# A change to a kernel

A Trainium2 kernel in Tile. Each change is traced through the code before it is run; then its result is given, and at the end why.

## The inputs

From the reference program:

~~~python
D_MODEL = 1024
BATCH = 1
SEQ = 256
DEPTH = 1
MIX_WIDTH = D_MODEL
MLA_WIDTH = MIX_WIDTH // 2
RET_WIDTH = MIX_WIDTH - MLA_WIDTH
MLA_HEADS = 4
MLA_NOPE_DIM = 128
MLA_ROPE_DIM = 64
MLA_QK_DIM = MLA_NOPE_DIM + MLA_ROPE_DIM
MLA_V_DIM = MLA_WIDTH // MLA_HEADS
MLA_Q_RANK = 256
MLA_KV_RANK = 128
Q_BLOCK = 128
RET_HEADS = 4
RET_HEAD_DIM = RET_WIDTH // RET_HEADS
RET_CHUNK = 128
MEM_TOKENS = 256
CROSS_HEADS = 4
CROSS_HEAD_DIM = D_MODEL // CROSS_HEADS
N_GROUPS = 4
EXPERTS_PER_GROUP = 8
N_EXPERTS = N_GROUPS * EXPERTS_PER_GROUP
TOP_K = 2
EXPERT_FF = 256
ROPE_BASE = 10000.0
EPS = 1e-6
NEG_INF = -1e30
IN_SPLITS = (MLA_Q_RANK, MLA_KV_RANK, MLA_ROPE_DIM, RET_WIDTH, RET_WIDTH, RET_WIDTH, RET_WIDTH)
IN_COLS = sum(IN_SPLITS)
DEPTH_2 = 2
HEAD_DIM = 64
FOX_HEADS = 8
FOX_WIDTH = FOX_HEADS * HEAD_DIM
POOL_GROUPS = 4
POOL_WINDOWS = (2, 4, 8, 16)
POOL_WIDTH = D_MODEL - FOX_WIDTH
POOL_GROUP_DIM = POOL_WIDTH // POOL_GROUPS
RWKV_HEADS = D_MODEL // HEAD_DIM
def setup_inputs(seed=0):
    out = dict(first_inputs(seed))
    for name, value in second_inputs(seed + 1).items():
        if name != "x":
            out[name + "_2"] = value
    return out
def setup_inputs(seed=0):
    import zlib
    import numpy as np
    out = dict(_drawn_inputs(seed))
    spreads = {}
    factors = {'mla_q_norm_g': 7.082,
     'mla_kv_norm_g': 8.0,
     'mla_q_qk_g': 8.0,
     'mla_k_qk_g': 8.0,
     'ret_gn_g': 13.815,
     'cross_norm_g': 8.0,
     'mem_norm_g': 4.01,
     'cross_q_qk_g': 4.271,
     'cross_k_qk_g': 4.673,
     'hy_f_bias_2': 21.808,
     'hy_q_gain_2': 118.944,
     'hy_k_gain_2': 123.4,
     'rw_k_k_2': 200.0,
     'rw_ln_b_2': 200.0,
     'moe_norm_g': 8.0,
     'router_b_group': 8.0,
     'router_b_expert': 8.0,
     'ffn_norm_2': 3.246,
     'hy_pool_scale_2': 33.063,
     'rw_w0_2': 3.654,
     'rw_w1_2': 8.0,
     'rw_w2_2': 8.0,
     'rw_a0_2': 2.776,
     'rw_a1_2': 3.354,
     'rw_a2_2': 3.321,
     'rw_k_a_2': 20.662,
     'rw_r_k_2': 2.979,
     'rw_ln_w_2': 44.842}
    for name, (base, spread) in spreads.items():
        noise = np.random.default_rng([zlib.crc32(name.encode()), seed]).standard_normal(out[name].shape)
        drawn = base * np.exp(spread * noise) if base else spread * noise
        out[name] = __import__('jax').numpy.asarray(drawn.astype(out[name].dtype))
    for name, factor in factors.items():
        out[name] = (out[name] * factor).astype(out[name].dtype)
    return out
~~~

## The kernel

This version passes the check below. Parts that the changes do not touch are left out, as marked.

~~~python
import math
from contextlib import ExitStack, contextmanager
from itertools import chain
import numpy as np
import concourse.bass as bass
import concourse.tile as tile
from concourse import mybir
F32 = mybir.dt.float32
F32R = mybir.dt.float32r
I32 = mybir.dt.int32
U32 = mybir.dt.uint32
AF = mybir.ActivationFunctionType
ALU = mybir.AluOpType
AX = mybir.AxisListType
PSUM = bass.MemoryType.PSUM
P = 128
D = 1024
T = 256
NEG = -1e30
EPS = 1e-6
NRAW = 5
# ... lines 22 to 31 stand in the diff
    f32 = np.float32
    i = np.arange(P)
    causal = np.where(i[None, :] <= i[:, None], 0.0, NEG)
    inv = [np.power(10000.0, -np.arange(n, dtype=np.float64) / n).astype(f32) for n in (32, 64)]
    c["base"] = np.concatenate([np.eye(P), causal, np.tile(np.concatenate(inv)[None, :], (P, 1))], axis=1).astype(f32)
    j, t = np.arange(P)[:, None], np.arange(T)[None, :]
    ret = []
    for h in range(4):
        lg = math.log1p(-(2.0 ** (-5 - h)))
        ret.append(np.where(t >= j, np.exp((t - j) * lg) * (128 ** -0.5), 0.0))
# ... lines 42 to 45 left out
    tt = np.arange(T)
# ... lines 47 to 87 left out
def pack(inp):
# ... lines 89 to 92 left out
    g, u, d = (np.asarray(inp[f"expert_w_{n}"])[0] for n in ("gate", "up", "down"))
# ... lines 94 to 102 left out
class Feat:
    def __init__(self, b, nk, tag, bufs, pool=None):
        self.h = []
        for k in range(0, nk, 4):
            n = min(4, nk - k)
            self.h.append(
                [
                    (pool or b.pp).tile([P, n * T], F32R, tag=tag if tag == "k4" else f"{tag}{s}", bufs=bufs or 2, name=b.nm(tag)).rearrange("p (k c) -> p k c", k=n)
                    for s in range(2)
                ]
            )
    def k(self, k, lo=0, hi=T):
        return [self.h[k // 4][s][:, k % 4, lo:hi] for s in range(2)]
    def blk(self, k, n, lo=0, hi=T):
        return [self.h[k // 4][s][:, k % 4 : k % 4 + n, lo:hi] for s in range(2)]
# ... lines 118 to 120 left out
    def k(self, k, lo=0, hi=T):
        return [self.h[k // 4][:, k % 4, s, lo:hi] for s in range(2)]
# ... lines 123 to 126 left out
        self.f, self.k0 = f, k0
    def k(self, k, lo=0, hi=T):
        return self.f.k(self.k0 + k, lo, hi)
class Norm:
# ... lines 131 to 134 left out
    def half(self, c):
        b = self.b
        for i in range(2 * c, 2 * c + 2):
# ... lines 138 to 141 left out
            for k in range(2):
                f1, f2 = self.f.k(2 * i + k)
                src = ps[:, k * T : (k + 1) * T]
# ... lines 145 to 147 left out
        self.last = i_.ins, j_.ins
# ... lines 149 to 164 left out
class Block:
    def __init__(self, ctx, tc, I, C, out, dbg=None, phases="ABCDEFG"):
        self.ctx, self.tc, self.nc, self.I, self.C, self.out = ctx, tc, tc.nc, I, C, out
# ... lines 168 to 170 left out
        self.wp = e(tc.tile_pool(name="wp", bufs=1))
# ... lines 172 to 176 left out
        self.n2, self.n4, self.nf, self.nw, self.sw = 8, 4, 4, 3, 1024
        self.sp = self.side = self.last_split = self.sub = None
        self.held, self.early = {}, {}
# ... lines 180 to 182 left out
        if "A" in phases or "B" in phases:
            with tc.tile_pool(name="pM", bufs=1, reuse_waits="tile") as self.pm:
                if "A" in phases:
                    self.n2, self.nw, self.sw = 6, 4, 512
                    with tc.tile_pool(name="pA", bufs=1, reuse_waits="tile") as self.pp:
                        x = self.phase_a(x, "B" in phases)
                    self.dump("xA", x)
                if "B" in phases:
# ... lines 191 to 195 left out
                    with tc.tile_pool(name="pB", bufs=1, reuse_waits="tile") as self.pp:
# ... lines 197 to 199 left out
        if "C" in phases:
# ... lines 201 to 203 left out
            with tc.tile_pool(name="pC", bufs=1, reuse_waits="tile") as self.pp:
# ... lines 205 to 211 left out
        self.n2, self.nf, self.nw, self.sw = 8, 4, 3, 1024
        for l, (a, b) in enumerate(("DE", "FG")):
            self.ffn_pool = None
            if a in phases:
                with tc.tile_pool(name="p" + a, bufs=1, reuse_waits="tile") as self.pp:
# ... lines 217 to 231 left out
    def right(self, name):
        return self.tc.tile_pool(name=name, bufs=1, side="right", reuse_waits="tile")
    def nm(self, s="t"):
        self.n += 1
        return f"{s}_{self.n}"
    def t(self, shape, tag, bufs=1, dt=F32):
        pool = self.small if shape[-1] * (shape[1] if len(shape) > 2 else 1) <= 32 else self.side or self.pp
        return pool.tile(list(shape), dt, tag=tag, bufs=bufs, name=self.nm(tag))
    def s2(self, n, p=P):
        return self.pp.tile([P, 512], F32, tag="s2", bufs=self.n2, name=self.nm("s2"))[:p, :n]
    def s4(self, n, p=P):
        return self.pp.tile([P, 1024], F32, tag="s4", bufs=self.n4, name=self.nm("s4"))[:p, :n]
    def psa(self, w=512):
        return self.pa.tile([P, 512], F32, tag="acc", name=self.nm("acc"))[:, :w]
    def psb(self, w=512, p=P):
        return self.pb.tile([P, 512], F32, tag="ps", name=self.nm("ps"))[:p, :w]
# ... lines 248 to 253 left out
    def mm(self, out, lhsT, rhs, start, stop):
        return self.nc.tensor.matmul(out, lhsT, rhs, start=start, stop=stop, skip_group_check=True)
    def mm3(self, out, a, b, start, stop):
        self.mm(out, a[0], b[0], start, False)
        self.mm(out, a[0], b[1], False, False)
        self.mm(out, a[1], b[0], False, stop)
    def tr(self, out, in_):
        k = in_.shape[0]
        self.nc.tensor.transpose(out, in_, self.ident[:k, :k])
    def act(self, out, in_, func=AF.Copy, **kw):
        self.nc.scalar.activation(out, in_, func, **kw)
    def tt(self, out, a, b, op):
        self.nc.vector.tensor_tensor(out, a, b, op)
    def stt(self, out, a, s, b, op0=ALU.mult, op1=ALU.mult):
        self.nc.vector.scalar_tensor_tensor(out, a, s, b, op0, op1)
    def ts(self, out, a, s1, s2=None, op0=ALU.mult, op1=None):
# ... lines 270 to 281 left out
    def split(self, src, tag="f", bufs=2):
        shape = list(src.shape)
# ... lines 284 to 291 left out
    def split_to(self, a, b, src, sub=None):
        i = self.nc.scalar.copy(a, src)
        j = (sub or self.nc.vector).tensor_tensor(b, src, a.bitcast(F32), ALU.subtract)
        self.last_split = i.ins, j.ins
    @contextmanager
    def behind(self, *ins):
        with ExitStack() as s:
            for i in ins:
                s.enter_context(self.tc.issue_after(i))
            yield
# ... lines 302 to 305 left out
    def wchunk(self, w, k0, nk, c0, ncol):
        if (k0, nk, c0, ncol) in self.early:
            return self.early.pop((k0, nk, c0, ncol))
        r = self.wp.tile([P, CW], F32, tag="w", bufs=NRAW, name=self.nm("w"))
        r = r[:, : nk * ncol].rearrange("p (k c) -> p k c", k=nk)
        ins = self.nc.sync.dma_start(r, w[k0 * P : (k0 + nk) * P, c0 : c0 + ncol].rearrange("(k p) c -> p k c", p=P))
        if self.ahead < 18:
            with self.behind(ins.ins):
                self.load_experts(1)
        return r
    def wsplit(self, r):
        nk, ncol = r.shape[1], r.shape[2]
        step = max(1, self.sw // ncol)
        out = []
        for k0 in range(0, nk, step):
            n = min(step, nk - k0)
            w = max(self.sw, ncol)
            ab = [
                (self.sp or self.pp).tile([P, w], F32R, tag=f"w{s}", bufs=self.nw, name=self.nm("ws"))[: r.shape[0], : n * ncol].rearrange("p (k c) -> p k c", k=n)
                for s in (1, 2)
            ]
            self.split_to(*ab, r[:, k0 : k0 + n, :], self.sub)
            out += [[ab[0][:, j, :], ab[1][:, j, :]] for j in range(n)]
        return out
    def lin_tm_g(self, f, w, c0, ncol, nk, evac, ts=(0, 1)):
        ps = {t: self.psa(ncol) for t in ts}
        step = min(nk, CW // ncol)
        for k0 in range(0, nk, step):
            kk = min(step, nk - k0)
            w12 = self.held.get((k0, c0)) or self.wsplit(self.wchunk(w, k0, kk, c0, ncol))
            for k in range(kk):
                for t in ts:
                    self.mm3(
                        ps[t],
                        f.k(k0 + k, t * P, (t + 1) * P),
                        w12[k],
                        k0 + k == 0,
                        k0 + k == nk - 1,
                    )
            if k0 + step >= nk:
                for late in [evac(t, ps[t]) for t in ts]:
                    if late:
                        late()
            yield
    def lin_tm(self, *a):
        for _ in self.lin_tm_g(*a):
# ... lines 352 to 355 left out
        for _ in range(n):
# ... lines 357 to 372 left out
        at = 0
# ... lines 374 to 385 left out
    def to_fm(self, src, nk, f, t, k0=0):
# ... lines 387 to 393 left out
    def new_f(self, nk=8, tag="f", bufs=None):
        return Feat(self, nk, tag, bufs or self.nf)
# ... lines 396 to 413 left out
        ps = self.psb(T)
# ... lines 415 to 427 left out
        sq = self.s2(512).rearrange("p (h w) -> p h w", h=H)
# ... lines 429 to 442 left out
        kk = self.s2(2 * n).rearrange("p (t n) -> p t n", t=2)
        self.ts(kk, ang, 1.0 / (2 * math.pi))
        magic = 12582912.0
        self.ts(kk, kk, magic, op0=ALU.add)
        self.ts(kk, kk, magic, op0=ALU.subtract)
# ... lines 448 to 476 left out
    def softmax(self, ps, n, H, scale, diag=None):
# ... lines 478 to 488 left out
        nm = self.t([P, 8], "nmx", 4)[:, :H]
# ... lines 490 to 494 left out
        rc = self.t([P, 8], "rc", 4)[:, :H]
# ... lines 496 to 499 left out
    def phase_a(self, x, with_memory):
        nc, I = self.nc, self.I
        rows = self.vec_b(I["rowA"], 1280, "rowA")
        gq, gkv, gqq, gkk, gg = (rows[:, a:b] for a, b in ((0, 256), (256, 384), (384, 576), (576, 768), (768, 1280)))
        f, rx, _ = self.norm_fm([x[:, 0, :], x[:, 1, :]], self.col["attn_norm_g"])
# ... lines 505 to 507 left out
        W = I["w_in"][0]
# ... lines 509 to 553 left out
        mix = self.mla(cb, fc, gqq, gkk)
# ... lines 555 to 560 left out
    def lin_res(self, f, w, x, after=None, parts=((0, (0, 1), 0), (1, (0, 1), 1))):
# ... lines 562 to 572 left out
        nc, I = self.nc, self.I
        mix = self.new_f()
# ... lines 575 to 645 left out
        fq, fk = FeatView(fc, 0), FeatView(fc, 2)
# ... lines 647 to 683 left out
    def units(self, scores, turn, us, n, after=None):
# ... lines 685 to 707 left out
        ps = self.psb(512)
# ... lines 709 to 746 left out
    def memory(self):
        nc, I = self.nc, self.I
        m = self.pm.tile([P, 2, D], F32, name="mem")
        nc.gpsimd.dma_start(m, I["mem"][0].rearrange("(t p) d -> p t d", p=P))
        rows = self.pm.tile([P, 512], F32, name="rowB")
# ... lines 752 to 755 left out
        W = I["cross_w_kv"][0]
# ... lines 757 to 759 left out
            def k(_, *a):
                return box["f"].k(*a)
# ... lines 762 to 768 left out
        nc, I = self.nc, self.I
        self.fillers(*self.rest)
        self.fill(2)
        f, _, he = self.norm_fm([x[:, 0, :], x[:, 1, :]], self.col["cross_norm_g"], self.po, "o")
# ... lines 773 to 807 left out
    def cross_out(self, o, x, after=None):
# ... lines 809 to 827 left out
    def phase_c(self, x, o, with_next):
        nc, I = self.nc, self.I
# ... lines 830 to 843 left out
        pl = self.psb(72).rearrange("p (t e) -> p t e", t=2)
# ... lines 845 to 873 left out
        s2 = self.t([P, 2], "ssD")
        self.tt(s2, ss[:, :, 0], ss[:, :, 1], ALU.add)
        r = self.rstd(s2, 1.0 / D, EPS, self.small.tile([P, 2], F32, name="rC"))
        lg = self.pp.tile([P, 2, 36], F32, name="lg")
        self.tt(lg, pl, r.unsqueeze(2).broadcast_to([P, 2, 36]), ALU.mult)
        route = self.route(lg, bb, iota)
        A = next(route)
        pp = self.psb(64).rearrange("p (t e) -> p t e", t=2)
# ... lines 882 to 893 left out
        Pm, ins = slots(0)
# ... lines 895 to 904 left out
        for g in range(8):
# ... lines 906 to 972 left out
            if g < 7:
                with self.tc.issue_after(got.ins):
                    Pm, _ = slots(g + 1)
        for n in range(2):
            for t in range(2):
                sl = slice(n * 512, (n + 1) * 512)
# ... lines 979 to 985 left out
    def overflow(self, x, r, gain, over, acc, ow):
        nc = self.nc
        W = self.I["experts"].rearrange("(g n h) p c -> g n h p c", n=12, h=2)
        raw = lambda n: ow[:, :n]
# ... lines 990 to 999 left out
        with self.tc.For_i(0, 8) as g, self.tc.For_i(0, 2) as i, self.tc.For_i(0, 2) as j:
# ... lines 1001 to 1005 left out
            for b in range(2):
                pg, pu = self.psb(T), self.psb(T)
# ... lines 1008 to 1025 left out
    def route(self, lg, bb, iota):
# ... lines 1027 to 1032 left out
        def best(v, nm_):
            top, at = tl(nm_ + "m", 8), self.pp.tile([P, 8], U32, name=nm_ + "i")
# ... lines 1035 to 1059 left out
        for t in both:
            last = nc.vector.scalar_tensor_tensor(A[:, t], iota[:, :32], ei[t][:, 1:2], A[:, t], ALU.is_equal, ALU.add)
# ... lines 1062 to 1076 left out
    def lin_fm_g(self, f, w, c0, ncol, nk, evac):
        for j in range(0, ncol, 256):
            ps = self.psa(512)
            for k0 in range(0, nk, 4):
                kk = min(4, nk - k0)
                w12 = self.wsplit(self.wchunk(w, k0, kk, c0 + j, 256))
                self.fm_acc(ps, w12, f, k0, kk, nk)
                if k0 + 4 >= nk:
                    evac(j // 256, ps)
                yield
    def lin_fm(self, *a):
        for _ in self.lin_fm_g(*a):
            pass
    def fm_acc(self, ps, w12, f, k0, kk, nk):
        for k in range(kk):
            for b in range(2):
                self.mm3(
                    ps[:, b * T : (b + 1) * T],
                    [w[:, b * P : (b + 1) * P] for w in w12[k]],
                    f.k(k0 + k),
                    k0 + k == 0 and b == 0,
                    k0 + k == nk - 1,
                )
    def phase_d(self, x, with_ffn):
        nc, I = self.nc, self.I
        I = {k[:-2]: v for k, v in I.items() if k.endswith("_2")}
        side = self.right("pDs")
        self.side = side.__enter__()
        rows = self.t([P, 128], "rowD", 1)
        gq, gk = rows[:, :64], rows[:, 64:]
        band = self.t([P, 4, 384], "band", 1)
        pw = self.t([P, 4, P], "pw", 1)
        psc = self.t([P, 4], "psc", 1)
        f, rx, he = self.norm_fm([x[:, 0, :], x[:, 1, :]], self.col["mix_norm_2"][:, :8])
        W = I["hy_w_in"][0]
# ... lines 1112 to 1148 left out
        def pools():
            for g in range(0, 4, 2):
                pp = self.psb(512)
                for j in range(2):
                    us = [u[:, k, (g + j) * P : (g + j + 1) * P] for k in range(2)]
                    self.mm(pp[:, j * T : (j + 1) * T], us[0], band[:, g + j, :T], True, False)
                    self.mm(pp[:, j * T + P : (j + 1) * T], us[1], band[:, g + j, T:], False, True)
                pl = self.s2(512)
# ... lines 1157 to 1160 left out
                for j in range(2):
                    src = pm[:, j * T : (j + 1) * T]
# ... lines 1163 to 1170 left out
        def forget():
            r = self.wchunk(W, 0, 8, 2048, 8)
            w12 = [self.pp.tile([P, 1024], F32R, tag=f"w{s}", bufs=self.nw, name=self.nm("ws")).rearrange("p (k r h) -> p k r h", k=8, r=16) for s in (1, 2)]
# ... lines 1174 to 1195 left out
        def turn(p, t, h0, par):
            H = 4 // (t + 1)
            hs = slice(h0 + par, h0 + 2 * H, 2)
            for kt in range(t + 1):
# ... lines 1200 to 1202 left out
                src = pq.rearrange("p (h c) -> p h c", h=H)
# ... lines 1204 to 1207 left out
        self.fillers(
            self.lin_tm_g(f, W, 1024, 512, 8, lambda t, ps: self.act(v[:, t, :], ps, scale=rx[t])),
            self.lin_fm_g(f, W, 1536, 512, 8, sg_evac),
            self.lin_tm_g(f, W, 2056, 512, 8, lambda t, ps: self.act(u[:, t, :], ps, scale=rx[t])),
# ... lines 1212 to 1218 left out
        nc.sync.dma_start(pw, I["hy_pool_w"][0].rearrange("g c d -> c g d"))
# ... lines 1220 to 1224 left out
        self.act(sg, sg, AF.Sigmoid)
        for h0 in range(0, 8, 4):
            po = self.psb(512)
            for h in range(h0, h0 + 4):
                r = slice(h % 2 * 64, h % 2 * 64 + 64)
                c = (h - h0) // 2 * T
                self.mm(po[r, c : c + T], v[:, 0, h * 64 : (h + 1) * 64], pT[0][:, h, :], True, False)
                self.mm(po[r, c + P : c + T], v[:, 1, h * 64 : (h + 1) * 64], pT[1][:, h, :], False, True)
            b = h0 // 2
            z = self.s2(512).rearrange("p (b c) -> p b c", b=2)
            self.tt(z, po.rearrange("p (b c) -> p b c", b=2), sg[:, b : b + 2, :], ALU.mult)
            self.split_to(*o.blk(b, 2), z)
        side.__exit__(None, None, None)
        self.side = None
        return self.lin_res(o, I["hy_w_out"][0], x, self.open_ffn(x, 0) if with_ffn else None)
    def phase_f(self, x, with_ffn):
        nc = self.nc
        I = {k[3:-2]: v[0] for k, v in self.I.items() if k.startswith("rw_")}
        self.n2, self.nf, self.nw, self.sw = 7, 3, 3, 512
        side_ = self.right("pFs")
        side = side_.__enter__()
        c_ = {}
        for n in ("cum", "gmask", "sel"):
            c_[n] = side.tile(list(self.C[n].shape), F32, name="c_" + n)
        k8 = lambda slot, w=2048: (self.pp if slot in (0, 6) else side).tile([P, 2080], F32, tag=f"k8{slot}", bufs=1, name=self.nm("k8"))[:, :w]
        k4 = lambda n, tag="k4", bufs=8: side.tile([P, D], F32, tag=tag, bufs=bufs, name=self.nm(n))
        k32 = lambda n: k4(n).rearrange("p (a b) -> p a b", a=32)
        fmt = lambda slot: k8(slot).rearrange("p (i c t) -> p i c t", i=8, c=4)
        kb = lambda n, dt=F32: self.pp.tile([P, 4160], dt, tag="kb", bufs=1, name=self.nm(n))
        sg = kb("sg")[:, :2048].rearrange("p (t d) -> p t d", t=2)
        mu = self.col["rw_mu_2"]
        a0c, kkc, kac, rkc = (self.col[f"rw_{n}_2"] for n in ("a0", "k_k", "k_a", "r_k"))
        hF = k8(0).rearrange("p (k c) -> p k c", k=8)
        dF = k8(6).rearrange("p (k c) -> p k c", k=8)
        dg = self.norm_diag([x[:, 0, :], x[:, 1, :]])
        with self.behind(self.rooted):
            for n, ap in c_.items():
                nc.gpsimd.dma_start(ap, self.C[n])
        for b in range(4):
            ps = self.psb(512)
            for k in range(2):
                for t in range(2):
                    self.mm(ps[:, k * T + t * P : k * T + (t + 1) * P], x[:, t, (2 * b + k) * P : (2 * b + k + 1) * P], dg[t], True, True)
            for k in range(2):
                self.act(hF[:, 2 * b + k, :], ps[:, k * T : (k + 1) * T], AF.Copy, scale=self.col["mix_norm_2"][:, 8 + 2 * b + k : 9 + 2 * b + k])
# ... lines 1270 to 1284 stand in the diff
                xm = self.s2(512).rearrange("p (k c) -> p k c", k=2)
                for k in range(2):
                    c = i * 8 + b + k
# ... lines 1288 to 1361 stand in the diff
        em = k8(4, 2080).rearrange("p (i c j) -> p i c j", i=8, c=4)
        for t in range(2):
            for i in range(0, 8, 2):
                pc = self.psb(260)
                for b in range(2):
                    self.mm(pc[:, b * 130 : b * 130 + 130], sg[:, t, (i + b) * P : (i + b + 1) * P], c_["cum"], True, True)
                pv = pc.rearrange("p (b c j) -> p b c j", b=2, c=2)
                for d, sc in ((ep, 1.0), (em, -1.0)):
                    self.act(d[:, i : i + 2, 2 * t : 2 * t + 2, :], pv, AF.Exp, scale=sc)
        Dc = side.tile([P, 8, 3], F32, name="Dc")
        self.tt(Dc, ep[:, :, 0:3, 64], em[:, :, 1:4, 0], ALU.mult)
        def fl(ap):
            return ap.rearrange("p i c t -> p (i c) t")
        def f4(ap):
            return ap.rearrange("p i (c q) t -> p (i c) q t", q=2)
        def p4(ps):
            return ps.rearrange("p (n q t) -> p n q t", q=2, t=64)
# ... lines 1379 to 1387 stand in the diff
        Us = lambda q: slice(64 - 64 * q, 128 - 64 * q)
        def v_evac(c):
            cs = slice(c * 512, c * 512 + 512)
            def go(t, ps):
                for q in range(2):
                    self.act(UV[2 * t + q][Ks(q), cs], ps[Ks(q)])
            return go
        kan = side.tile([P, 8], F32, name="kan")
        self.ts(kan, kac, -1.0, 1.0, ALU.mult, ALU.add)
        KB = kb("kb")[:, :4096].rearrange("p (i c x) -> p i c x", i=8, c=4)
        pairs = KB.rearrange("p i (c q) (h t) -> p (i c) (q h) t", q=2, h=2)
        keys = lambda sl: pairs[:, 2 * sl.start : 2 * sl.stop, 0:4:3, :]
        taken = lambda sl: pairs[:, 2 * sl.start : 2 * sl.stop, 1:3, :]
        kT = lambda rh, i, c: KB[rh, i, c, Ks(c % 2)]
        bT = lambda rh, i, c: KB[rh, i, c, Us(c % 2)]
        sel = c_["sel"]
        bon = side.tile([P, 2, 16], F32, name="bon")
# ... lines 1405 to 1419 stand in the diff
                self.act(sq[:, bs], ps[:, bs], AF.Square, scale=kkc[:, i : i + 1])
            nr = self.t([P, 2, 4], "nr", 2)
            self.ts(nr, head_sums(sq, sel.unsqueeze(1).broadcast_to([P, 2, 2])), 1e-24, op0=ALU.max)
            nc.vector.reciprocal(nr, nr)
            nx = self.s2(512).rearrange("p (t h w) -> p t h w", t=2, h=4)
            self.scaled = nc.scalar.activation(nx, nr.unsqueeze(3).broadcast_to([P, 2, 4, 64]), AF.Sqrt).ins
            for b in range(2):
                i = 2 * j + b
                self.act(taken(slice(i, i + 1)), p4(ps[:, b * T : (b + 1) * T]), AF.Copy, scale=kkc[:, i : i + 1])
            for b in range(2):
                i = 2 * j + b
                self.act(am[:, b * T : (b + 1) * T], av[:, i].rearrange("p c t -> p (c t)"), AF.Identity, scale=kac[:, i : i + 1], bias=kan[:, i : i + 1])
            pn = self.psb(512)
            for b in range(2):
                for t in range(2):
                    self.tr(pn[:, b * T + t * P : b * T + (t + 1) * P], nx[:, t, 2 * b : 2 * b + 2, :].rearrange("p h w -> p (h w)"))
            kk = taken(sl)
            self.tt(kk, kk, p4(pn), ALU.mult)
            self.stt(f4(ar[:, sl, :, 0, :]), kk, -1.0, f4(ep[:, sl, :, 0:64]), ALU.mult, ALU.mult)
# ... lines 1439 to 1470 stand in the diff
        nc.gpsimd.memset(Xl.rearrange("p a b -> p (a b)")[:, 0 : 1024 : 33], 1.0)
        gm = c_["gmask"]
        halves = [slice(64 * hh, 64 * hh + 64) for hh in range(2)]
        for p in range(2):
            pl = [self.psb(512).rearrange("p (n x) -> p n x", n=8) for _ in range(2)]
            for i in range(8):
                for q in range(2):
                    for ps, rh in zip(pl, halves):
                        last = self.mm(ps[Us(q), i, :], bT(rh, i, 2 * p + q), ar[rh, i, 2 * p + q, 0, :], True, True)
            for hh in range(2):
                for q in range(2):
                    for b in range(2):
                        r = slice(Us(q).start + 32 * b, Us(q).start + 32 * b + 32)
# ... lines 1484 to 1494 stand in the diff
            G.append(k8((2, 3, 4, 0)[c]).rearrange("p (h x) -> p h x", h=16))
            nc.gpsimd.memset(G[c][Us(q), :, 0:64], 0.0)
            parts = (Ks(q), slice(0, 64)), (slice(0, P), slice(64, P))
            for i0 in (0, 4):
                pp = [self.psa(512).rearrange("p (n x) -> p n x", n=4) for _ in range(2)]
                for i in range(i0, i0 + 4):
                    for ps, rh in zip(pp, halves):
                        self.mm(ps[:, i - i0, :], KB[rh, i, c, :], ar[rh, i, c, :, :].rearrange("p x t -> p (x t)"), True, True)
                for hh, ps in enumerate(pp):
                    for r, cs_ in parts:
                        if c == 3:
                            m = gm[r, P * q + cs_.start : P * q + cs_.stop].unsqueeze(1).broadcast_to([r.stop - r.start, 4, 64])
# ... lines 1507 to 1509 left out
                yield
            for r, cs_ in parts if c != 3 else ():
                m = gm[r, P * q + cs_.start : P * q + cs_.stop].unsqueeze(1)
                nc.gpsimd.tensor_tensor(G[c][r, :, cs_], G[c][r, :, cs_], m.broadcast_to([m.shape[0], 16, 64]), ALU.mult)
        BK = [k4("BK") for c in range(3)]
        def turned(c):
            for i0 in (0, 4):
                ps = self.psa(512)
                for i in range(i0, i0 + 4):
                    self.tr(ps[:, (i - i0) * P : (i - i0 + 1) * P], KB[:, i, c, :])
                self.act(BK[c][:, i0 * P : (i0 + 4) * P], ps)
                yield
        for c in range(4):
# ... lines 1523 to 1543 stand in the diff
                    for q in range(2):
                        for ps, rh in zip(pl, halves):
                            self.mm(ps[r[q], 8 * p + i, :], ar[rh, i, 2 * p + q, 0, 32:64], bT(rh, i, 2 * p + q)[:, 0:32], True, True)
            for hh in range(2):
                for q in range(2):
                    self.act(Lo[r[q], hh::2, :], pl[hh][r[q]])
            yield
# ... lines 1551 to 1559 stand in the diff
        X = [self.pp.tile([P, D], F32R, tag="f1", bufs=self.nf, name=self.nm("X")).bitcast(F32).rearrange("p (n t) -> p n t", n=16) for _ in range(2)]
        P1 = Ll
        places = [(p, q, slice(16 * p, 16 * p + 16), *(slice(Us(q).start + s, Us(q).start + s + 32) for s in (0, 32))) for p in range(2) for q in range(2)]
        for p, q, ns, b0, b1 in places:
            nc.gpsimd.memset(X[p][b1, :, 0:32], 0.0)
        def merge(lhs, rk, rhs, copies):
            for p in range(2):
                ps = self.psb(512).rearrange("p (n s) -> p n s", n=16)
# ... lines 1568 to 1572 left out
        def to_p1(ps, p, q, ns, b0, b1):
            self.moved = nc.vector.tensor_copy(P1[b0, ns], ps[b0]).ins
        def to_x(ps, p, q, ns, b0, b1):
            self.merged = nc.vector.tensor_copy(X[p][b0, :, 32:64], ps[b0]).ins
        merge(Lo, 1, XC, to_p1)
        merge(YC, 0, P1, to_x)
        with self.behind(self.moved):
            for p, q, ns, b0, b1 in places:
                self.act(X[p][b0, :, 0:32], XC[b0, ns])
                filled = nc.scalar.copy(X[p][b1, :, 32:64], XC[b1, ns])
        held = {}
        both = kb("held", F32R)[:, :4096].rearrange("p (n s k c) -> p n s k c", n=2, s=2, k=2)
        for k0 in (0, 2):
            r = self.wchunk(I["w_o"], k0, 2, 512, 512)
            ab = both[:, k0 // 2]
            with self.behind(self.merged, filled.ins):
                self.split_to(ab[:, 0], ab[:, 1], r)
            held[k0, 512] = [[ab[:, 0, k], ab[:, 1, k]] for k in range(2)]
        gb = [[self.s2(512) for _ in range(2)] for _ in range(2)]
        pool = nc.gpsimd.tensor_tensor
        h8 = lambda ap: ap.rearrange("p (h c) -> p h c", h=8)
        for p in range(2):
            for hb in range(2):
                for q in range(2):
                    bq = bon[Ks(q), p, hb::2].unsqueeze(2).broadcast_to([64, 8, 64])
                    pool(h8(gb[p][hb][Ks(q)]), h8(UV[2 * p + q][Ks(q), hb * 512 : hb * 512 + 512]), bq, ALU.mult)
        Rp = [k4("R") for q in range(2)]
        for q in range(2):
            ins = nc.gpsimd.memset(Rp[q][Ks(q)], 0.0)
        for hb in range(2):
            sl = slice(hb * 512, (hb + 1) * 512)
            ln = [self.s2(512) for _ in range(2)]
            for n in range(2):
                nc.gpsimd.dma_start(ln[n], self.I["rowF"][n * D + hb * 512 : n * D + hb * 512 + 512].partition_broadcast(P))
            with self.tc.issue_after(ins.ins):
                for p in range(2):
                    pool(gb[p][hb], gb[p][hb], ln[1], ALU.add)
                    pool(gb[p][hb], gb[p][hb], gt[p][:, sl], ALU.mult)
                    pool(gt[p][:, sl], ln[0], gt[p][:, sl], ALU.mult)
        S = [None]
        states = k4("S").rearrange("p (n i v) -> p n i v", n=2, i=8)
        o = self.new_f()
        yss, todo = [], []
        hs_ = lambda h: slice((h % 2 * 8 + h // 2) * 64, (h % 2 * 8 + h // 2 + 1) * 64)
        cs = lambda h: slice(h // 2 * 64, h // 2 * 64 + 64)
        heads = [range(hb, 16, 2) for hb in range(2)]
        half = [slice(hb * 512, hb * 512 + 512) for hb in range(2)]
        pr, pu = [self.psb(512) for _ in range(2)], [self.psb(512) for _ in range(2)]
# ... lines 1621 to 1640 left out
        for c in range(4):
# ... lines 1642 to 1660 left out
            if c < 3:
                S.append(states[:, c % 2])
                for hb in range(2):
# ... lines 1664 to 1671 left out
                    ins = nc.vector.tensor_tensor(new, pv, Dc[r, :, c].unsqueeze(2).broadcast_to([64, 8, 64]), ALU.mult)
# ... lines 1673 to 1692 left out
        self.held = held
# ... lines 1694 to 1701 left out
        self.held = {}
        self.n2, self.n4, self.nf, self.nw, self.sw = 8, 4, 4, 3, 1024
# ... lines 1704 to 1706 left out
        pp = self.ffn_pool.__enter__()
# ... lines 1708 to 1723 left out
    def ffn(self, x, l):
        nc, I = self.nc, self.I
        self.pp, self.side, self.n2, self.nf, self.nw, self.sw = self.ffn_set
# ... lines 1727 to 1732 left out
        def down(c, h12):
            ws = []
# ... lines 1735 to 1738 left out
            steps = [(b, *a) for a in places for b in range(2)] if c == n - 1 else [(b, *a) for b in range(2) for a in places]
# ... lines 1740 to 1747 left out
        def paired(ps, w12, k0):
            for k in range(4):
                for b in range(2):
                    a1, a2 = [w[:, b * P : (b + 1) * P] for w in w12[k]]
# ... lines 1752 to 1759 left out
        for c in range(n):
            prods = []
            for w in (wg, wu):
                ps = self.psb(512) if c == 0 else [self.psb(512) for _ in range(2)]
                for k0 in (0, 4):
                    if first:
                        w12 = first.pop(0)
                    else:
                        with self.behind(*self.ffn_norm.last if c == 0 else ()):
                            w12 = self.wsplit(self.wchunk(w, k0, 4, c * 256, 256))
# ... lines 1770 to 1774 left out
            pg, pu = prods
# ... lines 1776 to 1787 left out
        for t in range(2):
            for m in range(2):
                sl = slice(m * 512, (m + 1) * 512)
                self.stt(x[:, t, sl], acc[2 * t + m], rx[t], x[:, t, sl], ALU.mult, ALU.add)
        return x
    def group_norm(self, ps, H, W, eps, engines=2, root=False):
# ... lines 1794 to 1815 left out
        for h in range(H):
            sl = slice(h * W, (h + 1) * W)
# ... lines 1818 to 1826 left out
def kernel(**inputs):
# ... lines 1828 to 1830 left out
    arrays, I, C = {}, {}, {}
    inputs = {k: np.asarray(v) for k, v in inputs.items()}
    inputs.update(pack(inputs))
    for name in _INS:
        a = np.ascontiguousarray(inputs[name])
        arrays[f"in_{name}_dram"] = a
        I[name] = nc.dram_tensor(f"in_{name}_dram", a.shape, mybir.dt.from_np(a.dtype), kind="ExternalInput").ap()
# ... lines 1838 to 1846 left out
~~~

## The check

Each version is built for the chip and then run in the instruction-level simulator with its race detector on. The run must end, and the outputs must be finite and agree with the reference within bounds. A version can fail by a data race, a semaphore race, a deadlock, NaN or inf, wrong values, a read of memory that it has not written, or a refusal by the build. The simulator fills memory that was never written with NaN and refuses most reads of bytes that still belong to an earlier tile. Tile gives a tile its slot at its first write; tiles of one tag take their slots in the order in which the code first writes them, while other ready work may be reordered; a deadlock over slots is found when the kernel is built.

## Change 1, to the kernel above

~~~diff
--- before.py
+++ after.py
@@ -22,10 +22,10 @@
 NPC = 10
 CW = 1024
 BETWEEN = dict(
-    keys=("v", "", "", "v", "", "", "", "v"),
-    removals=("v", "v", "", ""),
-    substitution="vcvvpgpggtgtppgttppt",
-    chunks=(("", "", "tt"), ("p", "p", ""), ("", "", ""), ("", "", "")),
+    keys=("", "", "", "", "", "", "", ""),
+    removals=("r", "", "", ""),
+    substitution={0: "r", 4: "r", 8: "rc", 12: "r", 16: "r", 20: "r", 24: "r", 28: "pvpvpvtptvpvvvpvtptgggggtt"},
+    chunks=(("", "", ""), ("p", "p", ""), ("", "", ""), ("", "", "")),
 )
 def make_consts():
     c = {}
@@ -1270,15 +1270,6 @@
             s = slice(2 * b, 2 * b + 2)
             self.tt(dF[:, s, 1:], hF[:, s, : T - 1], hF[:, s, 1:], ALU.subtract)
             self.ts(dF[:, s, 0:1], hF[:, s, 0:1], -1.0)
-        def mix_apart(i):
-            f = Feat(self, 8, "k4", 8, side)
-            for b in range(0, 8, 2):
-                xm = k4("xm", "uv", 2)[:, :512].rearrange("p (k c) -> p k c", k=2)
-                m = mu[:, i * 8 + b : i * 8 + b + 2].unsqueeze(2).broadcast_to([P, 2, T])
-                nc.gpsimd.tensor_tensor(xm, dF[:, b : b + 2, :], m, ALU.mult)
-                nc.gpsimd.tensor_tensor(xm, xm, hF[:, b : b + 2, :], ALU.add)
-                self.split_to(*f.blk(b, 2), xm, nc.gpsimd)
-            return f
         def mix(i, f=None, blocks=range(0, 8, 2)):
             f = f or self.new_f()
             for b in blocks:
@@ -1288,74 +1279,50 @@
                     self.stt(xm[:, k, :], dF[:, b + k, :], mu[:, c : c + 1], hF[:, b + k, :], ALU.mult, ALU.add)
                 self.split_to(*f.blk(b, 2), xm)
             return f
-        def rows(ap, n, extra=None):
+        def rows(ap, n, extra=None, at=0):
             r = self.wp.tile([P, CW], F32, tag="w", bufs=NRAW, name=self.nm("w"))
-            nc.sync.dma_start(r[:n], ap)
-            m = n
+            nc.sync.dma_start(r[at : at + n], ap)
             if extra is not None:
-                nc.sync.dma_start(r[n : n + 1], extra.unsqueeze(0))
-                m = n + 1
-            return self.wsplit(r[:m].rearrange("p (k c) -> p k c", k=2))
-        def small_split(n):
-            return [self.pp.tile([P, T], F32R, tag=f"lo{s}", bufs=2, name=self.nm("lo"))[:n] for s in range(2)]
-        def low_rank(f, w1):
-            ps = self.psb(T, 64)
-            w12 = self.wsplit(self.wchunk(w1, 0, 8, 0, 64))
-            for k in range(8):
-                self.mm3(ps, w12[k], f.k(k), k == 0, k == 7)
-            return ps
-        def low_split(ps, func, n):
-            u = self.s2(T, n)
-            if n > 64:
-                nc.vector.memset(u[64:n], 1.0)
-            self.act(u[:64], ps, func)
-            us = small_split(n)
-            self.split_to(us[0], us[1], u)
-            return us
-        fa = mix_apart(4)
-        fg = mix_apart(5)
+                nc.sync.dma_start(r[at + n : at + n + 1], extra.unsqueeze(0))
+            return r
+        def scaled(r, parts):
+            nk = r.shape[1]
+            m = self.s2(nk * r.shape[2]).rearrange("p (k c) -> p k c", k=nk)
+            return m, [
+                nc.vector.tensor_tensor(
+                    m[:, :, c0 : c0 + n], r[:, :, c0 : c0 + n], mu[:, i * 8 + k0 : i * 8 + k0 + nk].unsqueeze(2).broadcast_to([P, nk, n]), ALU.mult
+                )
+                for i, k0, c0, n in parts
+            ]
+        wl = self.wp.tile([P, CW], F32, tag="w", bufs=NRAW, name=self.nm("w")).rearrange("p (k c) -> p k c", k=8)
+        for n, c0 in (("w1", 0), ("a1", 64)):
+            nc.sync.dma_start(wl[:, :, c0 : c0 + 64], I[n].rearrange("(k p) c -> p k c", p=P))
+        w2 = rows(I["w2"], 64, I["w0"])
+        a2 = rows(I["a2"], 64, at=64)
+        ws = [scaled(wl[:, k0 : k0 + 4], ((1, k0, 0, 64), (4, k0, 64, 64)))[0] for k0 in (0, 4)]
+        pw = self.psb(T)
+        for k in range(8):
+            self.mm(pw, wl[:, k, :], hF[:, k, :], k == 0, False)
+        for k in range(8):
+            self.mm(pw, ws[k // 4][:, k % 4, :], dF[:, k, :], False, k == 7)
+        lo = self.pp.tile([P, T], F32, tag="lo", bufs=2, name=self.nm("lo"))
+        ua = self.pp.tile([P, T], F32, tag="lo", bufs=2, name=self.nm("lo"))
+        uw = lo[:65]
+        nc.vector.memset(lo[64:65], 1.0)
+        self.act(uw[:64], pw[:64], AF.Tanh)
+        nc.vector.tensor_copy(ua[64:], pw[64:])
+        fk = mix(2)
         ar = side.tile([P, 4096], F32, name="ar").rearrange("p (i c x t) -> p i c x t", i=8, c=4, x=2)
-        fr = mix(0)
-        fw = self.new_f()
-        pr = [self.psa(512) for _ in range(4)]
-        for k in range(8):
-            raw = self.wchunk(I["w_r"], k, 1, 0, D)
-            for j in range(4):
-                if j % 2 == 0:
-                    w = self.wsplit(raw[:, :, j * 256 : j * 256 + 512])[0]
-                self.fm_acc(pr[j], [[a[:, j % 2 * 256 : j % 2 * 256 + 256] for a in w]], fr, k, 1, 8)
-            if k in range(1, 5, 1):
-                with self.behind(*self.last_split):
-                    mix(1, fw, (2 * (k - 1) // 1,))
-        for j in range(4):
-            self.act(ar[:, 2 * j : 2 * j + 2, :, 1, :].rearrange("p i c t -> p (i c) t"), pr[j].rearrange("p (n t) -> p n t", t=64))
-        uw = low_split(low_rank(fw, I["w1"]), AF.Tanh, 65)
-        ua = low_split(low_rank(fa, I["a1"]), AF.Copy, 64)
-        pg = self.psb(512)
-        for k0 in (0, 4):
-            w12 = self.wsplit(self.wchunk(I["g1"], k0, 4, 0, 160))
-            for k in range(4):
-                for b, n in ((0, P), (1, 32)):
-                    self.mm3(pg[:n, b * T : (b + 1) * T], [w[:, b * P : b * P + n] for w in w12[k]], fg.k(k0 + k), k0 + k == 0 and b == 0, k0 + k == 7)
-        gu = []
-        for b, n in ((0, P), (1, 32)):
-            u = self.pp.tile([P, T], F32, tag="lg", bufs=2, name=self.nm("lg"))[:n]
-            self.act(u, pg[:n, b * T : (b + 1) * T], AF.Sigmoid)
-            gu.append(u)
-        ws = rows(I["w2"], 64, I["w0"])
         for t in range(2):
             for c in range(2):
                 po = self.psb(512)
-                self.mm3(po, [q[:, t * P : (t + 1) * P] for q in uw], ws[c], True, True)
+                self.mm(po, uw[:, t * P : (t + 1) * P], w2[:65, c * 512 : c * 512 + 512], True, True)
                 self.act(sg[:, t, c * 512 : c * 512 + 512], po, AF.Sigmoid)
-        fv = mix_apart(3)
-        ws = rows(I["a2"], 64)
         av = fmt(2)
         for i in range(0, 8, 2):
             po = self.psb(512)
             for b in range(2):
-                j = i + b
-                self.mm3(po[:, b * T : (b + 1) * T], [q[:, j % 4 * P : (j % 4 + 1) * P] for q in ws[j // 4]], ua, True, True)
+                self.mm(po[:, b * T : (b + 1) * T], a2[64:, (i + b) * P : (i + b + 1) * P], ua[64:], True, True)
             for b in range(2):
                 self.act(av[:, i + b].rearrange("p c t -> p (c t)"), po[:, b * T : (b + 1) * T], AF.Sigmoid, bias=a0c[:, i + b : i + b + 1])
         ep = k8(3, 2080).rearrange("p (i c j) -> p i c j", i=8, c=4)
@@ -1379,9 +1346,6 @@
         def p3(ps):
             return ps.rearrange("p (n t) -> p n t", t=64)
         arx = lambda x_, sl: ar[:, sl, :, x_, :].rearrange("p i c t -> p (i c) t")
-        for j in range(4):
-            sl = slice(2 * j, 2 * j + 2)
-            self.tt(arx(1, sl), arx(1, sl), fl(ep[:, sl, :, 1:65]), ALU.mult)
         uv = k8(6)
         UV = [uv[:, :D], uv[:, D:], k4("UV", "uv", 2), k4("UV", "uv", 2)]
         Ks = lambda q: slice(64 * q, 64 * q + 64)
@@ -1405,15 +1369,15 @@
         rks = side.tile([P, 8, 2], F32, name="rks")
         self.tt(rks, sel.unsqueeze(1).broadcast_to([P, 8, 2]), rkc.unsqueeze(2).broadcast_to([P, 8, 2]), ALU.mult)
         sums = []
-        def head_sums(src, by):
-            ps = self.psb(8).rearrange("p (t h) -> p t h", t=2)
+        def head_sums(src, by, psum=None):
+            ps = (psum or self.psb)(8).rearrange("p (t h) -> p t h", t=2)
             for t in range(2):
                 for b in range(2):
                     self.mm(ps[:, t, 2 * b : 2 * b + 2], src[:, b * T + t * P : b * T + (t + 1) * P], by[:, b], True, True)
             return ps
         def k_evac(j, ps):
             sl = slice(2 * j, 2 * j + 2)
-            sq, am, bo = self.s2(512), self.s2(512), self.s2(512)
+            sq, am = self.s2(512), self.s2(512)
             for b in range(2):
                 i = 2 * j + b
                 bs = slice(b * T, (b + 1) * T)
@@ -1439,32 +1403,63 @@
             self.tt(kk, kk, f4(be[:, sl]), ALU.mult)
             self.tt(am, am, ps, ALU.mult)
             self.tt(keys(sl), p4(am), f4(em[:, sl, :, 1:65]), ALU.mult)
+        def r_evac(j, ps):
+            sl = slice(2 * j, 2 * j + 2)
+            bo = self.s2(512)
+            self.tt(arx(1, sl), p3(ps), fl(ep[:, sl, :, 1:65]), ALU.mult)
             nc.gpsimd.tensor_tensor(p4(bo), f4(ar[:, sl, :, 1, :]), keys(sl), ALU.mult)
             sums.append((j, bo))
             if j:
                 bonus()
         def bonus():
             j, bo = sums.pop(0)
-            nc.vector.tensor_copy(bon[:, :, 4 * j : 4 * j + 4], head_sums(bo, rks[:, 2 * j : 2 * j + 2, :]))
-        fk = mix(2)
-        be = fmt(0)
+            nc.vector.tensor_copy(bon[:, :, 4 * j : 4 * j + 4], head_sums(bo, rks[:, 2 * j : 2 * j + 2, :], self.psa))
+        be = ar[:, :, :, 1, :]
         for j in range(4):
             sl = slice(2 * j, 2 * j + 2)
-            nc.gpsimd.tensor_tensor(fl(be[:, sl]), fl(av[:, sl]), fl(em[:, sl, :, 1:65]), ALU.mult)
-        def aside(steps):
-            self.sub = nc.gpsimd
-            for _ in steps:
-                self.sub = None
+            self.tt(fl(be[:, sl]), fl(av[:, sl]), fl(em[:, sl, :, 1:65]), ALU.mult)
+        fr = mix(0, Feat(self, 8, "k4", 8, side))
+        fv = [self.pp.tile([P, D], F32R, tag=f"f{s}", bufs=self.nf, name=self.nm("fv")).bitcast(F32).rearrange("p (k c) -> p k c", k=4) for s in (0, 1)]
+        for k in range(8):
+            self.stt(fv[k // 4][:, k % 4, :], dF[:, k, :], mu[:, 24 + k : 25 + k], hF[:, k, :], ALU.mult, ALU.add)
+        pg = self.psb(320).rearrange("p (t c) -> p t c", t=2)
+        for k0, nk in ((0, 6), (6, 2)):
+            r = self.wchunk(I["g1"], k0, nk, 0, 160)
+            for k1 in range(0, nk, 3):
+                n = min(3, nk - k1)
+                m, _ = scaled(r[:, k1 : k1 + n], ((5, k0 + k1, 0, 160),))
+                for k in range(n):
+                    kk = k0 + k1 + k
+                    for t in range(2):
+                        for f_, w_ in ((hF, r[:, k1 + k]), (dF, m[:, k])):
+                            self.mm(pg[:, t], f_[:, kk, t * P : (t + 1) * P], w_, kk == 0 and t == 0 and f_ is hF, kk == 7 and f_ is dF)
+        gs = self.s2(320).rearrange("p (t c) -> p t c", t=2)
+        self.act(gs, pg, AF.Sigmoid)
+        gu = [self.pp.tile([P, T], F32, tag="lg", bufs=2, name=self.nm("lg"))[:n] for n in (P, 32)]
+        for (b, n), u in zip(((0, P), (1, 32)), gu):
+            ps = self.psb(T, n)
+            for t in range(2):
+                self.tr(ps[:, t * P : (t + 1) * P], gs[:, t, b * P : b * P + n])
+            nc.vector.tensor_copy(u, ps)
+        def values():
+            for c in range(2):
+                ps = [self.psa(512) for _ in range(2)]
+                for k0 in range(0, 8, 2):
+                    w = self.wchunk(I["w_v"], k0, 2, c * 512, 512)
+                    for k in (k0, k0 + 1):
+                        for t in range(2):
+                            self.mm(ps[t], fv[k // 4][:, k % 4, t * P : (t + 1) * P], w[:, k - k0], k == 0, k == 7)
+                    if k0 < 6:
+                        yield
+                for t in range(2):
+                    v_evac(c)(t, ps[t])
                 yield
-                self.sub = nc.gpsimd
-            self.sub = None
-        steps = {"v": chain.from_iterable(aside(self.lin_tm_g(fv, I["w_v"], c * 512, 512, 8, v_evac(c))) for c in range(2))}
+        steps = {"v": values(), "r": self.lin_fm_g(fr, I["w_r"], 0, D, 8, r_evac)}
         def run(spec):
             for k in spec:
                 next(steps[k], None)
         for s, _ in zip(BETWEEN["keys"], self.lin_fm_g(fk, I["w_k"], 0, D, 8, k_evac)):
             run(s)
-        bonus()
         Lc, Lo, Ll, Xl = (k32(n) for n in ("Lc", "Lo", "Ll", "Xl"))
         XC = Lc
         nc.gpsimd.memset(Xl, 0.0)
@@ -1484,11 +1479,9 @@
                         self.act(Lc[r, 16 * p + hh : 16 * p + 16 : 2, :], pl[hh][r, :, 32 * b : 32 * b + 32])
                 run(BETWEEN["removals"][2 * p + hh])
         nc.vector.transpose(Ll, Lc.rearrange("p n t -> p t n"))
-        for s in range(31):
-            n, m = 31 - s, s + 1
-            pr = self.s2(n * m).rearrange("p (a b) -> p a b", a=n)
-            self.tt(pr, Ll[:, m:, s : s + 1].broadcast_to([P, n, m]), Xl[:, s : s + 1, 0:m].broadcast_to([P, n, m]), ALU.mult)
-            self.tt(Xl[:, m:, 0:m], Xl[:, m:, 0:m], pr, ALU.add)
+        Lp = [self.psb(512).rearrange("p (t s) -> p t s", t=32) for _ in range(2)]
+        for h in range(2):
+            nc.scalar.copy(Lp[h], Ll[:, :, 16 * h : 16 * h + 16])
         G = []
         def products(c):
             q = c % 2
@@ -1523,21 +1516,17 @@
             nc.gpsimd.memset(UV[c][Us(c % 2)], 0.0)
         gt = []
         def gate():
-            gs_ = []
-            for b, n in ((0, P), (1, 32)):
-                gs_.append(small_split(n))
-                self.split_to(*gs_[b], gu[b])
-            gss = [rows(I["g2"][b * P : b * P + n, :], n) for b, n in ((0, P), (1, 32))]
+            g2 = [rows(I["g2"][b * P : b * P + n, :], n) for b, n in ((0, P), (1, 32))]
             gt.extend(self.wp.tile([P, CW], F32, tag="w", bufs=NRAW, name=self.nm("gt")) for _ in range(2))
             for c in range(2):
                 for t in range(2):
                     po = self.psa(512)
-                    for b in range(2):
-                        self.mm3(po, [q[:, t * P : (t + 1) * P] for q in gs_[b]], gss[b][c], b == 0, b == 1)
+                    for b, n in ((0, P), (1, 32)):
+                        self.mm(po, gu[b][:, t * P : (t + 1) * P], g2[b][:n, c * 512 : c * 512 + 512], b == 0, b == 1)
                     self.act(gt[t][:, c * 512 : c * 512 + 512], po)
                     yield
         def corners():
-            pl = [self.psb(512).rearrange("p (n s) -> p n s", n=16) for _ in range(2)]
+            pl = [self.psa(512).rearrange("p (n s) -> p n s", n=16) for _ in range(2)]
             r = [slice(Us(q).start + 32, Us(q).start + 64) for q in range(2)]
             for p in range(2):
                 for i in range(8):
@@ -1551,9 +1540,16 @@
         steps["c"] = corners()
         steps["p"] = chain.from_iterable(products(c) for c in range(4))
         steps["t"] = chain.from_iterable(turned(c) for c in range(3))
-        steps["g"] = aside(gate())
-        with self.behind(last.ins, self.scaled):
-            run(BETWEEN["substitution"])
+        steps["g"] = gate()
+        pr2 = self.psb(512)
+        for s in range(31):
+            n, m = 31 - s, s + 1
+            at = s % 2 * 256
+            pr = pr2[:, at : at + n * m].rearrange("p (a b) -> p a b", a=n)
+            self.tt(pr, Lp[s // 16][:, m:, s % 16 : s % 16 + 1].broadcast_to([P, n, m]), Xl[:, s : s + 1, 0:m].broadcast_to([P, n, m]), ALU.mult)
+            self.tt(Xl[:, m:, 0:m], Xl[:, m:, 0:m], pr, ALU.add)
+            with self.behind(last.ins, self.scaled):
+                run(BETWEEN["substitution"].get(s, ""))
         YC = k8(0)[:, :D].rearrange("p (a b) -> p a b", a=32)
         nc.vector.transpose(XC.rearrange("p n t -> p t n"), Xl)
         inverse = nc.vector.transpose(YC.rearrange("p n s -> p s n"), Xl.rearrange("p t s -> p s t"))
~~~

### Trace

1. Hunks in order.
 - `BETWEEN`: `keys` emptied, `removals` gives one `r`, `substitution` becomes a dict by step, and `chunks` keeps only `p`,`p` at c=1.
 - `mix_apart`, `low_split` and `low_rank` go. `scaled`, plain fp32 w1/a1/w2/a2 products and tiles `lo`, `ua` (tag `lo`) come.
 - The w_r, g1 and w_v work moves. `be` becomes `ar[:, :, :, 1, :]`; `fr` uses tag `k4`; `fv` uses `f0`/`f1`.
 - `r_evac` is new and `head_sums` can use `psa`. The final `bonus()` after the key loop is removed.
 - `Lp` (two `psb`) and `pr2` (one `psb`) hold the substitution in PSUM. `corners` moves to `psa`, and `gate` is plain fp32.
 - Helpers run inside the s loop. `YC = k8(0)` stays after it.

2. Low-rank part. `wl` is [P, 8, 128], with w1 in columns 0:64 and a1 in 64:128, both loaded before the matmuls. `scaled` fills all 128 columns of each 4-row block (4*128 = 512, which fits `s2`). `pw` puts w in partitions 0:64 and a in 64:128. Row 64 of `lo` is the memset 1.0 and rows 0:64 the Tanh. `w2[:65]` has rows 0:64 plus w0 at row 64. `a2[64:]` and `ua[64:]` both start at partition 64 with K=64. Every byte read has a writer.

3. Gate input. `wchunk(g1, 0, 6, 0, 160)` is 960 columns, within CW=1024; the second is 320. `scaled` uses 3*160 = 480. The start flag is set only at kk=0, t=0 with hF. At t=1 that flag is absent, and the bank's bits were cleared by the first matmul, so the first write to columns 160:320 overwrites. This matches the Trainium skill's PSUM page: `first_mm` clears the whole bank on the quadrants written. The transposes give 128 and 32 rows in `gu`. Sound.

4. Can `be` inside `ar` be overwritten too early? `be` is written after `av` and `em`. `k_evac` writes `ar[..., 0, :]` and reads `be[:, sl]` for j=0..3. The first `r_evac` comes at s=0, because `removals[0]` only advances the k0=0 half of j=0. All reads of `be` precede it in code, and Tile orders the overwrite behind them.

5. r turns: `lin_fm_g` over D yields 4*2 = 8 times. One comes from `removals` and seven from s = 0,4,8,12,16,20,24, total 8. So j=3 is evacuated at s=24, before any `p` reads `ar[..., 1, :]`.

6. Are all four bonus sums drained? At j=0, `sums` becomes [0] and `if j:` skips. At j=1 it appends 1 and pops 0. At j=2 it pops 1, and at j=3 it pops 2. Entry (3, bo) remains. The old code drained it with the `bonus()` after the key loop; the diff deletes that and adds no other call. So `bon[:, :, 12:16]` is never written. Later `bq = bon[Ks(q), p, hb::2]` reads all 16 columns, eight per hb. Columns 12 to 15 are unwritten. This is a fault at run time, on every schedule.

7. Substitution operands. n*m peaks at 16*16 = 256, so `at` 0 or 256 fits in 512 columns. The multiply reads one PSUM input (`Lp`) and one SBUF input (`Xl`). The add has one PSUM input, `pr`. That respects VectorE's limit of one PSUM tensor input. `Lp[h]` holds columns 16h..16h+15 and s%16 indexes it; s=30 takes `Lp[1]` column 14. Legal and correctly indexed.

8. PSUM pressure: `Lp` and `pr2` hold three `psb` tiles, and the helpers inside the loop use `psa`. Open `values()` holds two `psa`; `products` takes two and `turned` one, each evacuated before its yield. The old code held four `psa` at once in `pr`, so four exist there. The `pb` count is in omitted lines. The most `psb` tiles the printed old code holds together is four (`pr`, `pu`, two each), so three fit.

9. Slots of `k4`: `fr` takes four and Lc, Lo, Ll, Xl four more, which makes eight. `BK` is first written at s=28, after `fr` is finished. `f1`: `fk` takes two and `fv` one, with nf=3. `X` comes after both have been read. Fine.

10. Now the order on tag `k80` (bufs=1). The string at s=28, `pvpvpvtptvpvvvpvtptgggggtt`, is p v p v p v t p t v p v v v p v t p t g g g g g t t. That is seven p, eight v, six t and five g. Eight v match the 2*4 yields of `values`, and six t match 3*2. `products(c)` yields after i0=0 and i0=4, twice per c. So p1,p2 are c=0; p3,p4 c=1; p5,p6 c=2. The seventh p resumes after the last yield of c=2, does its masking, then enters `products(3)`. There `G.append(k8((2,3,4,0)[c]))` takes `k8(0)`, and the memset writes it at once.

11. What did the old string do? `vcvvpgpggtgtppgttppt` has six p, so c=3 began only in the chunk stage, after `YC`. In the new code `YC = k8(0)[:, :D]` comes after the loop and is first written by `inverse = nc.vector.transpose(YC..., Xl...)`. It therefore needs the one `k80` slot, behind G[3].

12. When is that slot released? G[3] still receives its i0=4 half at the eighth p, in the c=1 chunk, and is used by the last chunk. The chunk body lines are left out, but G[3] holds chunk 3's products and cannot be finished with earlier. The chunks solve with `X`, which `merge(YC, 0, P1, to_x)` fills: `X[p][b0, :, 32:64]` comes from YC. So YC waits for G[3]'s release, G[3]'s last use waits for the chunk results, these wait for `X`, and `X` waits for YC. Reordering cannot help, since first writes of one tag follow code order. The cycle closes.

13. The ninth p in total only exhausts the iterator (`next(..., None)`), and the fifth g likewise. Both are harmless.

14. Weighing. Two faults were found. The `k80` cycle (G[3] before YC on one buffer) is met when the kernel is built. The unwritten `bon` columns 12:16 would show only in a run. The one reservation on the cycle is the unprinted chunk body; if it did not close, the unwritten read would be met instead. The forecast is a deadlock over slots at build.

Verdict before the run: it deadlocks (chance of passing: 3 in 100).

### Result

The version deadlocked.

~~~text
DeadlockException: Deadlock detected!
Tile k8_1878_8336 (needed by I-8338, InstStreamTranspose from kernel.py::1555) is waiting for a slot of tag 'k80' of pool 'pF' (bufs=1); all of that tag's slots are held by k8_1864_8276.
Tile w_1953_9144 (needed by I-9145, InstDMACopy from kernel.py::311) is waiting for a slot of tag 'w' of pool 'wp' (bufs=5); all of that tag's slots are held by gt_1870_8302, gt_1871_8303, w_1886_8494, w_1887_8498, w_1944_9111.
Tile ws_1947_9117 (needed by I-9119, InstTensorCopy from kernel.py::293) is waiting for a slot of tag 'w1' of pool 'pF' (bufs=3); all of that tag's slots are held by ws_1940_9097, ws_1942_9101, ws_1945_9113.
If the tiles on a line above must be live at the same time, raise bufs= for their tag or give some of them another tag.
  line 1838, in kernel: with tile.TileContext(nc, schedule_with_timeline_sim=True) as tc:
~~~

## Trying a fix

Steps 10 to 12 found it: k8_1864_8276 is G[3], which the seventh `p` at step 28 makes, and k8_1878_8336 is YC, waiting at I-8338 for `k80`. That `p` must go. Step 6's undrained `bon` columns need a second `bonus()` at j=3.

~~~diff
--- before.py
+++ after.py
@@ -25,5 +25,5 @@
     keys=("", "", "", "", "", "", "", ""),
     removals=("r", "", "", ""),
-    substitution={0: "r", 4: "r", 8: "rc", 12: "r", 16: "r", 20: "r", 24: "r", 28: "pvpvpvtptvpvvvpvtptgggggtt"},
+    substitution={0: "r", 4: "r", 8: "rc", 12: "r", 16: "r", 20: "r", 24: "r", 28: "pvpvpvtptvpvvvpvttgggggtt"},
     chunks=(("", "", ""), ("p", "p", ""), ("", "", ""), ("", "", "")),
 )
@@ -1412,4 +1412,6 @@
             if j:
                 bonus()
+            if j == 3:
+                bonus()
         def bonus():
             j, bo = sums.pop(0)
~~~

Six `p` turns end at the last yield of products(2), so YC takes `k80` first, and the two `p` of the c=1 chunk then run products(3) whole, as in the passing kernel. The second `bonus()` takes one `psa` tile at s=24, when the r product is already read and no v turn is open. The waits on `w` and `w1` likely follow from the cycle. What remains is the unprinted pool sizes and the exactness of the new plain fp32 paths. Chance of passing: 85 in 100.

The patched version passed the check.

The run confirms that with six `p` at s = 28 the build gets past `k80`, and that `bon` passes with a second `bonus()` at j = 3; it ran on no chip. It cures the slot cycle for the check. The bonus hunk was not tested alone. Given up is products(3)'s first half, with G[2]'s masking, inside the substitution. A `bonus()` after the s loop would also drain the sums. That the `w` and `w1` waits follow from the cycle was a guess.

## Why change 1 failed

The deciding rule is that a slot is taken at the first write, in code order within a tag. It comes from the statement of the check. Before the change the `substitution` string also had six `p`, so `YC` was written before `products(3)` began.

The second fault was not shown by any run. Its rule is the statement's too: a version fails by a read of memory that it has not written. The `bonus()` after the key loop kept `bon` whole.

On a chip. The build stops while the instructions are being ordered, so no program exists and nothing reaches a chip.

On a chip. The build stops while the instructions are being ordered, so no program exists and nothing reaches a chip.

The trace in hindsight. The forecast was right. Steps 10 to 12 decided it, and the message confirms `k80` held ahead of the transpose. Recounted: 7 `p`, 8 `v`, 6 `t`, 5 `g`; the string before the change has 6 `p`.

Step 12 rested partly on left-out chunk and merge lines, as step 14 admitted for the chunk body; the result settles that G[3] was not released. Step 8's count of `psb` buffers also rested on left-out lines, and the patched version, which keeps those tiles, supports it by passing.

Step 6's second fault, the undrained fourth bonus, was hidden by the deadlock and never ran. The patched version does not have it: it calls `bonus()` 0, 1, 1 and 2 times for j = 0 to 3, four in all, so `bon` columns 12:16 are written.

To carry over. When a change moves generator steps across the first write of another tile of a tag that they also write, count the yields to see which tile is written first. Where the tag's slots, one or more, are then all held, check that one of the holders can be released without the tile that waits. Count the drains of any pending list too when its final call is removed.
